# A change to a kernel

A Trainium2 kernel in Tile. Each change is traced through the code before it is run; then its result is given, and at the end why.

## The inputs

From the reference program:

~~~python
D_MODEL = 1024
BATCH = 1
SEQ = 256
DEPTH = 4
N_MIXERS = 3
N_A_LAYERS = (DEPTH + 2) // 3
N_B_LAYERS = (DEPTH + 1) // 3
N_C_LAYERS = DEPTH // 3
N_MOD = 9
D_FF = 2816
HEAD_DIM = 64
BLOCK = 128
NORM_EPS = 1e-6
DA_HEADS = D_MODEL // (2 * HEAD_DIM)
DA_V_DIM = 2 * HEAD_DIM
SUBLN_EPS = 1e-5
RW_HEADS = D_MODEL // HEAD_DIM
RW_DECAY_LORA = 64
RW_ICLR_LORA = 64
RW_GATE_LORA = 160
RW_LNX_EPS = 64e-5
SW_Q_HEADS = D_MODEL // HEAD_DIM
SW_KV_HEADS = 2
SW_GROUP = SW_Q_HEADS // SW_KV_HEADS
SW_WINDOW = 128
SW_Q_DIM = SW_Q_HEADS * HEAD_DIM
SW_KV_DIM = SW_KV_HEADS * HEAD_DIM
kernel_name = "hybrid_diffattn_rwkv7_swasink_macaron"
_first_inputs = setup_inputs
~~~

The reference program's inputs, by name, type and shape:

~~~text
x: float32 [1, 256, 1024]
c: float32 [1, 1024]
norm_g: float32 [4, 3, 1024]
ada_w: float32 [4, 1024, 9216]
ada_b: float32 [4, 9216]
ffn_w_in: float32 [4, 2, 1024, 5632]
ffn_w_out: float32 [4, 2, 2816, 1024]
da_w_qkv: float32 [2, 1024, 3072]
da_w_o: float32 [2, 1024, 1024]
da_q_norm_g: float32 [2, 64]
da_k_norm_g: float32 [2, 64]
da_lambda: float32 [2, 4, 64]
da_subln_g: float32 [2, 128]
rw_mu: float32 [1, 6, 1024]
rw_w_rkv: float32 [1, 3, 1024, 1024]
rw_w_o: float32 [1, 1024, 1024]
rw_decay_w0: float32 [1, 1024]
rw_decay_w1: float32 [1, 1024, 64]
rw_decay_w2: float32 [1, 64, 1024]
rw_iclr_a0: float32 [1, 1024]
rw_iclr_a1: float32 [1, 1024, 64]
rw_iclr_a2: float32 [1, 64, 1024]
rw_gate_g1: float32 [1, 1024, 160]
rw_gate_g2: float32 [1, 160, 1024]
rw_k_k: float32 [1, 1024]
rw_k_a: float32 [1, 1024]
rw_r_k: float32 [1, 16, 64]
rw_lnx_g: float32 [1, 1024]
rw_lnx_b: float32 [1, 1024]
sw_w_qkv: float32 [1, 1024, 1280]
sw_w_o: float32 [1, 1024, 1024]
sw_q_norm_g: float32 [1, 64]
sw_k_norm_g: float32 [1, 64]
sw_sinks: float32 [1, 16]
~~~

## The kernel

This version passes the check below. Parts that the changes do not touch are left out, as marked.

~~~python
import math
from contextlib import ExitStack
import numpy as np
import concourse.bass as bass
from concourse import mybir
F32 = mybir.dt.float32
F32R = mybir.dt.float32r
I32 = mybir.dt.int32
BF16 = mybir.dt.bfloat16
AF = mybir.ActivationFunctionType
ALU = mybir.AluOpType
AX = mybir.AxisListType
P = 128
D = 1024
T = 256
ND = 8
DEPTH = 4
PA, PB = 2, 9
DFF = 2816
NPAIR = DFF // 256
NEG = -1e30
RW_PAUSE = (0, 1, 1, 2, 0, 1, 2, 1, 1, 1, 1, 1, 1, 1, 1, 1, 1, 2, 1)
DA_PAUSE = (2, 1, 2, 2, 1, 2, 2)
SW_PAUSE = (1, 1, 1, 1, 0, 2)
RW_LAG, RW_V = 9, 5
DA_ORDER = "3a4b5c67d"
FF_ADA, MIX_ADA = 16, (8, 4, 4)
EXPM05 = math.exp(-0.5)
def lambda_init(layer):
    return 0.8 - 0.6 * math.exp(-0.3 * layer)
VEC = {}
def _vec_layout():
    off = 0
    def put(name, n):
        nonlocal off
        VEC[name] = (off, n)
        off += n
# ... lines 38 to 49 left out
NVEC = _vec_layout()
CON = {}
def _const_layout():
    off = 0
    for name, n in (("ident", 128), ("ones", 128), ("bo", 128), ("abo", 128), ("zmask", 128),
                    ("lev", 5 * 64), ("reset", 256), ("same", 128), ("cen", 128)):
        CON[name] = (off, n)
        off += n
    return off
NCON = _const_layout()
def _constants():
    c = np.zeros((P, NCON), np.float32)
    def put(name, a):
        o, n = CON[name]
        c[:, o:o + n] = a
# ... lines 65 to 68 left out
    same = (r // 64) == (q // 64)
# ... lines 70 to 72 left out
    put("zmask", np.concatenate([r < q, r <= q], 1))
    lev = []
    for l in range(5):
        b = 1 << l
        lev.append((r == q) | (r // (2 * b) == q // (2 * b)) & ((r // b) % 2 == 1) & ((q // b) % 2 == 0))
    put("lev", np.concatenate(lev, 1))
    put("same", same)
    put("cen", np.eye(P) - same / 64.0)
    put("reset", np.broadcast_to((np.arange(T) % 64 != 0)[None], (P, T)))
    return c
def _masks():
    i = np.arange(P)
    r, q = i[:, None], i[None, :]
    caus, prev = np.where(q <= r, 0.0, NEG), np.where(q > r, 0.0, NEG)
    return np.concatenate([np.eye(P), caus, prev, caus], 1).astype(np.float32)
def _cols(v):
    v = np.asarray(v)
    n = v.size // D
    return v.reshape(n, ND, P).transpose(2, 0, 1).reshape(P, n * ND)
def _swap(w):
    s = w.shape
    return w.reshape(s[:-1] + (s[-1] // P, 2, 64))[..., ::-1, :].reshape(s)
def _colunits(w):
    n = w.shape[1] // 256
    return np.ascontiguousarray(w.reshape(ND, P, n, 256).transpose(2, 1, 0, 3).reshape(n, P, 2048))
def _rowunits(w):
    n = w.shape[0] // 256
    return np.ascontiguousarray(w.reshape(n, 2, P, D).transpose(0, 2, 1, 3).reshape(n, P, 2048))
# ... lines 101 to 106 left out
    def put(name, a):
        off, n = VEC[name]
        v[:, off:off + n] = a
# ... lines 110 to 164 left out
_INS = ["xT", "cb", "vec", "con", "msk", "lam", "ada", "ffi", "ffo", "daqk", "dav", "dao", "swqk", "swv", "swo", "rwr", "rwo",
        "rwl1", "rwl1b", "rwl2", "zero"]
FULL = [(l, s) for l in range(DEPTH) for s in range(3)]
class Trunk:
    def __init__(self, tc, ctx, aps, plan):
        self.tc, self.nc, self.A, self.plan = tc, tc.nc, aps, plan
        e = ctx.enter_context
        self.cst = e(tc.tile_pool(name="cst", bufs=1))
        self.xp = e(tc.tile_pool(name="xp", bufs=9))
        self.sm = e(tc.tile_pool(name="sm", bufs=2))
        self.nrm = e(tc.tile_pool(name="nrm", bufs=2))
        self.hp = e(tc.tile_pool(name="hp", bufs=10))
        self.sl = e(tc.tile_pool(name="sl", bufs=4))
        self.pp = e(tc.tile_pool(name="pp", bufs=2, space=bass.MemoryType.PSUM))
        self.adp = None
        self.uid = 0
    def n(self, s):
        self.uid += 1
        return f"{s}_{self.uid}"
    def ps(self, tag):
        return self.pp.tile([P, 512], F32, tag="ps" + tag, name=self.n("ps" + tag))
    def slab(self, tag, shape=(P, 2048), dtype=F32):
        return self.sl.tile(list(shape), dtype, tag=tag, name=self.n(tag))
    def fetch(self, src, cols=2048):
        raw = self.slab("raw")
        self.nc.sync.dma_start(raw[:, :cols], src)
        return raw
    def load(self, src, cols=2048, raw=None, pool=False):
        nc = self.nc
        if raw is None:
            raw = self.fetch(src, cols)
        hi = self.slab("hi", dtype=F32R)
        lo = self.slab("lo", dtype=F32R)
        for o in range(0, cols, self.chunk):
            sl = slice(o, min(o + self.chunk, cols))
            nc.scalar.copy(hi[:, sl], raw[:, sl])
            eng = nc.gpsimd if pool else nc.vector
            eng.tensor_tensor(lo[:, sl], raw[:, sl], hi[:, sl].bitcast(F32), op=ALU.subtract)
        return hi, lo
    def ahead(self, aps, lead=4):
        todo, got = list(aps), []
        def unit(u):
            while todo and len(got) < u + lead:
                got.append(self.load(*todo.pop(0)))
            return got[u]
        return unit
    def mm3(self, out, whi, wlo, ahi, alo, start, stop):
        nc = self.nc
        nc.tensor.matmul(out, whi, ahi, start=start, stop=False, skip_group_check=True)
        nc.tensor.matmul(out, whi, alo, start=False, stop=False, skip_group_check=True)
        nc.tensor.matmul(out, wlo, ahi, start=False, stop=stop, skip_group_check=True)
    def setup(self):
        nc, A = self.nc, self.A
        cb = self.cst.tile([P, D], F32, name="cb")
# ... lines 219 to 221 left out
        self.vec = self.cst.tile([P, NVEC], F32, name="vec")
        nc.sync.dma_start(self.vec, A["vec"])
        self.con = self.cst.tile([P, NCON], F32, name="con")
        self.msk = self.cst.tile([P, 512], BF16, name="msk")
        o = CON["abo"][0]
        self.x = []
        for d in range(ND):
            t = self.xp.tile([P, T], F32, tag="x", name=self.n("x"))
# ... lines 230 to 239 left out
    def c(self, name):
        o, n = CON[name]
        return self.con[:, o:o + n]
    def v(self, name, i=0):
        o, n = VEC[name]
        return self.vec[:, o + i:o + i + 1]
    def ada_unit(self, tag=None):
# ... lines 247 to 252 left out
        elif self.adp is not None:
            w = self.adp.tile([P, 2048], F32, tag="ada", name=self.n("ada"))
# ... lines 255 to 257 left out
        if u == 0:
            self.ada_raw[(l, m)] = self.sm.tile([P, ND], F32, tag="modr", bufs=5, name=self.n("modr"))
# ... lines 260 to 265 left out
        if u == 0:
            self.mods_p[(l, m)] = self.sm.tile([P, ND], F32, tag="mod", bufs=12, name=self.n("mod"))
# ... lines 268 to 286 left out
    def ada(self, n):
        for _ in range(n):
            self.ada_unit()
    def pump(self, l, n):
        self.acc_p += self.rate[(l, 1)] / n
        k = int(self.acc_p + 1e-6)
        self.acc_p -= k
        self.ada(k)
    def mod(self, l, m):
        while (l, m) not in self.mods:
            self.ada_unit()
        return self.mods[(l, m)]
    def rsqrt(self, ps, n, scale, eps, pool, floor=None, later=False, more=None):
        nc = self.nc
        w, nk = n * 32, n
        n += 0 if more is None else more.shape[1]
        if nk:
            t = pool.tile([P, w], F32, tag=f"rsq{nk}", name=self.n("rsqt"))
            nc.vector.transpose(t, ps)
        m_ = self.sm.tile([P, n], F32, tag=f"rm{n}", bufs=3, name=self.n("rm"))
        m = m_[:, :nk]
        if more is not None:
            nc.vector.tensor_scalar(m_[:, nk:], more, scale, eps, op0=ALU.mult, op1=ALU.add)
        g = nc.gpsimd
        if nk:
            first = t.rearrange("p (j q) -> p j q", q=32)[:, :, 0]
            if floor is None:
                g.tensor_scalar(m, first, scale, eps, op0=ALU.mult, op1=ALU.add)
            else:
                g.tensor_scalar(m, first, scale, floor, op0=ALU.mult, op1=ALU.max)
        m = m_
        y = self.sm.tile([P, n], F32, tag=f"ry{n}", bufs=3, name=self.n("ry"))
        z = self.sm.tile([P, n], F32, tag=f"ru{n}", bufs=3, name=self.n("rz"))
        f = self.sm.tile([P, n], F32, tag=f"rf{n}", bufs=3, name=self.n("rf"))
        g.tensor_scalar(y.bitcast(I32), m.bitcast(I32), -0.5, float(0x5f3759df), op0=ALU.mult, op1=ALU.add)
        for i in range(2):
            g.tensor_tensor(z, y, y, op=ALU.mult)
            g.tensor_tensor(z, z, m, op=ALU.mult)
            if i == 0:
                g.tensor_scalar(f, z, -0.5, 1.5, op0=ALU.mult, op1=ALU.add)
            else:
                g.tensor_scalar(f, z, 0.375, -1.25, op0=ALU.mult, op1=ALU.add)
                g.tensor_tensor(f, f, z, op=ALU.mult)
                g.tensor_scalar(f, f, 1.875, 1.0, op0=ALU.add, op1=ALU.mult)
            g.tensor_tensor(y, f, y, op=ALU.mult)
        def fin():
            if not nk:
                return None, y
            r = pool.tile([P, w], F32, tag=f"rsq{nk}", name=self.n("rsq"))
            nc.vector.transpose(r, y[:, :nk].unsqueeze(2).to_broadcast([P, nk, 32]))
            return r if more is None else (r, y[:, nk:])
        return fin if later else fin()
    def stat_begin(self):
        self.ssum = None
    def stat_add(self, d):
        nc = self.nc
        rw = self.nxt is not None and self.nxt[1] == 1 and self.nxt[0] % 3 == 1
        last = 3 if rw else 5
        sq = self.nrm.tile([P, T], F32, tag="sq", bufs=3, name=self.n("sq"))
# ... lines 346 to 348 left out
        elif d <= last:
            if d == 1:
                s = self.nrm.tile([P, T], F32, tag="ssum", bufs=1, name=self.n("ssum"))
# ... lines 352 to 363 left out
    def rstd(self):
        if self.ssum is not None:
            self.stat = self.ps("c")
            for i, t in enumerate(self.ssum):
                self.nc.tensor.matmul(self.stat[:, :T], self.c("ones"), t, start=(i == 0), stop=(i == 2))
        return self.rsqrt(self.stat[:, :T], 8, 1.0 / D, 1e-6, self.nrm)
    def pre(self, d, nxt):
# ... lines 371 to 376 left out
        if d == 0:
            ss = self.sm.tile([P, 2, ND, 2], F32R, tag="shs", bufs=1, name=self.n("shs"))
# ... lines 379 to 386 left out
        h = self.hp.tile([P, 2, T + 2], F32R, tag="h", name=self.n("xh"))
# ... lines 388 to 392 left out
    def make_h(self, l, s, tp, keep=False):
# ... lines 394 to 398 left out
        for d in range(ND):
            ac, sc = a[:, d:d + 1], sh[:, d:d + 1]
            if keep:
                t = tp.tile([P, T], F32, tag="hfk", bufs=ND, name=self.n("hfk"))
# ... lines 403 to 406 left out
            t = tp.tile([P, T], F32, tag="t1", bufs=self.t1, name=self.n("xr"))
            nc.vector.scalar_tensor_tensor(t, self.x[d], ac, r, op0=ALU.mult, op1=ALU.mult)
            h = self.hp.tile([P, 2, T + 2], F32R, tag="h", name=self.n("h"))
# ... lines 410 to 418 left out
        src, n = (self.xh, T + 2) if raw else (hs, T)
# ... lines 420 to 429 left out
    def unraw(self, bank, out, tag="ub"):
        nc = self.nc
        b = self.sm.tile([P, 1], F32, tag=tag, bufs=4, name=self.n(tag))
        nc.scalar.copy(b, bank[:, T:T + 1])
        nc.vector.tensor_tensor(out, bank[:, :T], self.rs, op=ALU.mult)
        return b
    def split(self, pool, tag, bufs, src, sbuf=True):
        nc = self.nc
        w = T + 2 if tag == "h" else T
        t = pool.tile([P, 2, w], F32R, tag=tag, bufs=bufs, name=self.n(tag))[:, :, :T]
        nc.scalar.copy(t[:, 0], src)
        nc.vector.tensor_tensor(t[:, 1], src, t[:, 0].bitcast(F32), op=ALU.subtract)
        return t
    def accs(self):
        c = [self.ps("c"), self.ps("c")]
        return c + [self.ps("b"), self.ps("b")]
    def out_part(self, acc, w, acts, first, last, ds):
        hi = w[0].rearrange("p (k c) -> p k c", k=2)
        lo = w[1].rearrange("p (k c) -> p k c", k=2)
        for d in ds:
            o = acc[d // 2][:, (d % 2) * T:(d % 2 + 1) * T]
            for f in range(2):
                cs = slice(d * P, (d + 1) * P)
                self.mm3(o, hi[:, f, cs], lo[:, f, cs], acts[f][0], acts[f][1],
                         start=(first and f == 0 and d % 2 == 0), stop=(last and f == 1))
    def out_last(self, acc, w, acts, gate, first=False):
        for d in range(0, ND, 2):
            self.out_part(acc, w, acts, first, True, (d, d + 1))
            self.residual(acc, d, gate)
            self.residual(acc, d + 1, gate)
    def residual(self, acc, d, gate):
        nc = self.nc
        t = self.xp.tile([P, T], F32, tag="x", name=self.n("x"))
        nc.vector.scalar_tensor_tensor(t, acc[d // 2][:, (d % 2) * T:(d % 2 + 1) * T], gate[:, d:d + 1], self.x[d],
                                       op0=ALU.mult, op1=ALU.add)
        self.x[d] = t
        if self.nxt is not None:
            self.stat_add(d)
            if not (self.nxt[1] == 1 and self.nxt[0] % 3 == 1):
                self.pre(d, self.nxt)
    def project(self, w, u, hs, out, korder=False, ks=range(ND), fs=None, own=False):
        hi = w[0].rearrange("p (k c) -> p k c", k=ND)
        lo = w[1].rearrange("p (k c) -> p k c", k=ND)
        fs = range(u) if fs is None else fs
        korder = korder or len(ks) == 1
        for k, f in ([(k, f) for k in ks for f in fs] if korder else [(k, f) for f in fs for k in ks]):
            cs = slice(f * P, (f + 1) * P)
            self.mm3(out[f], hi[:, k, cs], lo[:, k, cs], hs[k][:, 0], hs[k][:, 1], start=(k == 0 and (own or f == 0)), stop=(k == ND - 1))
    def load_rest(self):
        o = self.con_rest
        if o:
            self.nc.sync.dma_start(self.con[:, o:], self.A["con"][:, o:])
            self.con_rest = 0
            raw = self.fetch(self.A["msk"], 512)
            self.nc.scalar.copy(self.msk, raw[:, :512])
    def ffn(self, l, s):
        nc, A = self.nc, self.A
        half = 0 if s == 0 else 1
        base = (l * 2 + half) * NPAIR
        self.t1 = 4
        with ExitStack() as c:
            hp = c.enter_context(self.tc.tile_pool(name=self.n("fh"), bufs=1))
            self.adp = c.enter_context(self.tc.tile_pool(name=self.n("ad"), bufs=2))
# ... lines 493 to 505 left out
            for j in range(NPAIR + 1):
                if j == 5:
                    self.load_rest()
                if j < NPAIR:
# ... lines 510 to 517 left out
                    g = hp.tile([P, 2, 2, T], F32R, tag="g", bufs=2, name=self.n("g"))
                    sil = hp.tile([P, 512], F32, tag="sil", bufs=2, name=self.n("sil"))
                    gf = hp.tile([P, 512], F32, tag="gf", bufs=2, name=self.n("gf"))
# ... lines 521 to 582 left out
    def scores(self, qp, kn, window):
        nc = self.nc
        m3 = self.sm.tile([P, 2, 3], F32, tag="m3", bufs=3, name=self.n("m3"))
        mx = self.sm.tile([P, 2, 2], F32, tag="mx", bufs=3, name=self.n("mx"))
# ... lines 587 to 601 left out
    def probT(self, mp, attn):
        nc = self.nc
        pt = self.ps("d")
        for b in range(3):
            nc.tensor.transpose(pt[:, b * P:(b + 1) * P], attn[:, b * P:(b + 1) * P], self.c("ident"))
        sb = mp.tile([P, 384], F32, tag="pt", bufs=self.npt, name=self.n("pt"))
        nc.scalar.copy(sb, pt[:, :384])
        return sb
    def qknorm(self, mp, qs, ks=()):
# ... lines 611 to 614 left out
        for i, k in enumerate(ks):
            sq = mp.tile([P, T], F32, tag="sqk", bufs=2, name=self.n("ksq"))
# ... lines 617 to 620 left out
        for i, q in enumerate(qs):
            sq = mp.tile([P, T], F32, tag="sqk", bufs=2, name=self.n("qsq"))
# ... lines 623 to 629 left out
        def done():
            rk, rq = fin()
            r8 = self.sm.tile([P, nq, 2, 2], F32, tag="r8", bufs=4, name=self.n("r8"))
            nc.gpsimd.tensor_scalar_mul(r8, rq.rearrange("p (q b c) -> p q b c", q=nq, b=2), 0.125)
            return r8, rk
        return done
    def zero_tiles(self, pool, shape, tag, n):
        r = []
        for _ in range(n):
            t = pool.tile(shape, F32, tag=tag, bufs=n, name=self.n(tag))
            self.nc.gpsimd.memset(t, 0.0)
            r.append(t)
        return r
    @staticmethod
    def step(active):
        for g in list(active):
            if next(g, None) is None:
                active.remove(g)
# ... lines 648 to 664 left out
    def diff(self, l):
# ... lines 666 to 669 left out
        with ExitStack() as c:
            mp = c.enter_context(self.tc.tile_pool(name=self.n("da"), bufs=2))
            qpads = self.zero_tiles(mp, [P, 2, T], "qp", 3)
            self.load_rest()
            lamt = mp.tile([P, 256], F32, tag="sqk", bufs=2, name=self.n("lam"))
            nc.sync.dma_start(lamt, A["lam"][j])
            lam = lamt.rearrange("p (a b c) -> p a b c", a=2, b=2)
            pr = mp.tile([P, 2, 64], F32, tag="sqk", bufs=2, name=self.n("lpr"))
            nc.vector.tensor_tensor(pr, lam[:, :, 0], lam[:, :, 1], op=ALU.mult)
            ls = self.sm.tile([P, 2], F32, tag="ls", name=self.n("ls"))
            nc.vector.tensor_reduce(ls, pr, axis=AX.X, op=ALU.add)
            nc.scalar.activation(ls, ls, AF.Exp)
            nlam = self.sm.tile([P, 1], F32, tag="nlam", name=self.n("nlam"))
            nc.vector.scalar_tensor_tensor(nlam, ls[:, 1:2], -li, ls[:, 0:1], op0=ALU.add, op1=ALU.subtract)
            subg = self.sm.tile([P, 1], F32, tag="subg", name=self.n("subg"))
# ... lines 685 to 696 left out
            def head(h, qs, ks, raw):
                if raw:
                    sb = mp.tile([P, 512], F32, tag="qk", bufs=2, name=self.n("qk"))
# ... lines 700 to 712 left out
                kn = mp.tile([P, T], F32, tag="t1", bufs=self.t1, name=self.n("kn"))
# ... lines 714 to 716 left out
                nm = self.sm.tile([P, 2, 2], F32, tag="nm", bufs=3, name=self.n("nm"))
                nc.vector.scalar_tensor_tensor(nm, mx, -1.0, r8, op0=ALU.mult, op1=ALU.mult)
                sums = self.sm.tile([P, 2, 2], F32, tag="sums", bufs=3, name=self.n("sums"))
                s = mp.tile([P, 2, 384], F32, tag="s", bufs=2, name=self.n("s"))
# ... lines 721 to 725 left out
                rs = self.sm.tile([P, 2, 2], F32, tag="rs", bufs=3, name=self.n("rs"))
# ... lines 727 to 743 left out
                on = mp.tile([P, T], F32, tag="t1", bufs=self.t1, name=self.n("on"))
                nc.scalar.copy(on, ob[:, :T])
                sq = mp.tile([P, T], F32, tag="osq", bufs=2, name=self.n("osq"))
# ... lines 747 to 759 left out
            for i, (kind, h) in enumerate(todo[n0:]):
# ... lines 761 to 768 left out
                else:
# ... lines 770 to 778 left out
                    vs = mp.tile([P, 2, T], F32, tag="v", bufs=2, name=self.n("v"))
# ... lines 780 to 783 left out
    def slide(self, l):
        nc, A = self.nc, self.A
        self.t1, self.npt = 6, 4
        with ExitStack() as c:
            mp = c.enter_context(self.tc.tile_pool(name=self.n("sw"), bufs=2))
# ... lines 789 to 795 left out
            for i in range(2):
                sb = mp.tile([P, 512], F32, tag="qk", bufs=2, name=self.n("qk"))
# ... lines 798 to 810 left out
            vf = mp.tile([P, T], F32, tag="t1", bufs=self.t1, name=self.n("vf"))
            nc.scalar.copy(vf, vb[:, :T])
            vs = mp.tile([P, 2, P], F32, tag="vs", bufs=1, name=self.n("vs"))
            outs, active, kns = [], [], []
            def vtok():
                yield 1
                vt = self.ps("d")
                for tt in range(2):
                    nc.tensor.transpose(vt[:, tt * P:(tt + 1) * P], vf[:, tt * P:(tt + 1) * P], self.c("ident"))
                nc.scalar.copy(vs, vt[:, :T].rearrange("p (t e) -> p t e", t=2))
            def pads(ft, q):
                qp = qpads[ft % 4]
                for hh in range(2):
                    ps_ = slice(hh * 64, hh * 64 + 64)
                    nc.scalar.activation(qp[ps_, hh], q[ps_], AF.Copy, scale=self.v("swqg")[ps_])
            def heads(ft, r8):
                g = ft // 4
                banks, mx = self.scores(qpads[ft % 4], kns[0][:, g], True)
                s = mp.tile([P, 2, 384], F32, tag="s", bufs=2, name=self.n("s"))
                nm = self.sm.tile([P, 2, 2], F32, tag="nm", bufs=3, name=self.n("nm"))
                sums = self.sm.tile([P, 2, 2], F32, tag="sums", bufs=3, name=self.n("sums"))
                es = self.sm.tile([P, 2, 2], F32, tag="es", bufs=3, name=self.n("es"))
# ... lines 833 to 842 left out
                rs = self.sm.tile([P, 2, 2], F32, tag="rs", bufs=3, name=self.n("rs"))
# ... lines 844 to 860 left out
            def pair(u, fin):
                yield from self.pause(SW_PAUSE[0])
                r8, rk = fin()
                if u == 0:
                    kn = mp.tile([P, 2, T], F32, tag="kns", bufs=1, name=self.n("kns"))
# ... lines 866 to 899 left out
    def pause(n):
        for _ in range(n):
            yield 1
    def rwkv(self, l):
        nc, A = self.nc, self.A
        self.t1 = 4
        with ExitStack() as c0:
            rp = c0.enter_context(self.tc.tile_pool(name=self.n("rk"), bufs=1))
            lw2 = rp.tile([P, 3, D], F32, name=self.n("lw2"))
            lr = rp.tile([P, 4, T], F32, name=self.n("lr"))
            hw = rp.tile([P, 24], F32, name=self.n("hw"))
# ... lines 911 to 914 left out
            with ExitStack() as c:
                ap = c.enter_context(self.tc.tile_pool(name=self.n("ra"), bufs=1))
# ... lines 917 to 919 left out
                def unit(u):
                    while units and len(got) < u + 3:
                        got.append(self.load(units.pop(0)))
                    return got[u]
                unit(0)
                o = VEC["mu"][0]
                omu = ap.tile([P, 48], F32, name=self.n("omu"))
                nc.vector.tensor_scalar(omu, self.vec[:, o:o + 48], -1.0, 1.0, op0=ALU.mult, op1=ALU.add)
                sh, a = self.mod(l, 3), self.mod(l, 4)
                pt = ap.tile([P, ND, T + 1], F32, name=self.n("pt"))
# ... lines 930 to 932 left out
                def mixed(i, d):
                    t = ap.tile([P, T], F32, tag="mix", bufs=4, name=self.n("mix"))
                    om = omu[:, i * 8 + d:i * 8 + d + 1]
                    if i < 3:
                        nc.scalar.activation(t, pt[:, d, 1:], AF.Identity, scale=om, bias=sh[:, d:d + 1])
                    else:
                        nc.gpsimd.tensor_scalar(t, pt[:, d, 1:], om, sh[:, d:d + 1], op0=ALU.mult, op1=ALU.add)
                    nc.vector.scalar_tensor_tensor(t, pt[:, d, :T], self.v("mu", i * 8 + d), t, op0=ALU.mult,
                                                   op1=ALU.add)
                    return t
                rkv = []
                for i in range(3):
# ... lines 945 to 960 left out
                    if i == 0:
                        l1 = self.slab("raw")
                        nc.sync.dma_start(l1, A["rwl1"])
                        l1b = ap.tile([P, T], F32, name=self.n("l1b"))
# ... lines 965 to 988 left out
    def rw_core(self, c, l, rkv, lw2, lr, hw, ms, unit):
        nc, A = self.nc, self.A
        bp = c.enter_context(self.tc.tile_pool(name=self.n("rb"), bufs=2))
        f1 = lambda tag, bufs=1: bp.tile([P, T], F32, tag=tag, bufs=bufs, name=self.n(tag))
        hd = [slice(0, 64), slice(64, 128)]
        bkpads = self.zero_tiles(bp, [P, 2, 4, P], "bkpad", 1)
        zls = [self.zero_tiles(bp, [P, 4, P], f"zl{i}", 2) for i in range(2)]
        ydiag = self.zero_tiles(bp, [P, 4, P], "yd", 2)
        wuvs = self.zero_tiles(bp, [P, 4, 2, P], "wuv", 3)
        gts = self.zero_tiles(bp, [P, 2, P], "gt", 2)
        ident = self.c("ident")
        zm = self.c("zmask").unsqueeze(1).to_broadcast([P, 4, P])
        lev = self.c("lev").rearrange("p (l c) -> p l c", l=5)
        g4 = lambda b: b.rearrange("p (u c) -> p u c", u=4)
        outs = []
        def id4(h):
            return ident[hd[h], hd[h]].unsqueeze(1).to_broadcast([64, 4, 64])
        def tile_gen(d):
            par = d % 2
            inv = "ca"[par]
            zl, yd, wuv, gt, bkpad = zls[par], ydiag[par], wuvs[d % 3], gts[par], bkpads[0]
            dc = slice(d * P, (d + 1) * P)
            rr, kr, vr = (t[:, d] for t in rkv)
            keep = self.slab("raw")
# ... lines 1013 to 1017 left out
            kk, sg, av, ip, k2, sq = (tmp[:, 512 + i * T:512 + (i + 1) * T] for i in range(6))
            c4 = lambda t: t.rearrange("p (c t) -> p c t", c=4)
            pz = self.ps("b")
            nc.tensor.matmul(pz[:, :T], lw2[:, 0, dc], lr[:, 0], start=True, stop=True)
            nc.tensor.matmul(pz[:, T:], lw2[:, 0, dc], lr[:, 1], start=True, stop=True)
            nc.scalar.activation(kk, kr, AF.Copy, scale=self.v("kk", d))
            nc.scalar.activation(sq, kk, AF.Square)
            nc.scalar.activation(sg, pz[:, :T], AF.Tanh, scale=0.5, bias=hw[:, d:d + 1])
            nc.scalar.activation(av, pz[:, T:], AF.Tanh, scale=0.5, bias=hw[:, 8 + d:9 + d])
            yield from self.pause(RW_PAUSE[0])
            st = self.ps("b")
            nc.tensor.matmul(st[:, :T], self.c("bo"), sq, start=True, stop=True)
            nc.scalar.activation(sg, sg, AF.Copy, scale=0.5, bias=0.5)
            fin = self.rsqrt(st[:, :T], 8, 64.0, 0.0, bp, floor=1e-24, later=True)
            nc.vector.tensor_tensor_scan(sg, self.c("reset"), sg, 0.0, op0=ALU.mult, op1=ALU.add)
            pf = bp.tile([P, 4, 65], F32, tag="pf", bufs=3, name=self.n("pf"))
# ... lines 1034 to 1044 left out
            for cc in range(2):
                q = hd[1 - cc]
                nc.gpsimd.memset(wuv[hd[cc], cc::2, 0, 64:128], 0.0)
                nc.gpsimd.memset(wuv[hd[cc], cc::2, 1, 0:64], 0.0)
                nc.scalar.copy(wuv[q, cc::2, 0, 64:128], t2[q, :, 64:128])
                nc.scalar.copy(wuv[q, cc::2, 1, 0:64], t2[q, :, 0:64])
            yield from self.pause(RW_PAUSE[1])
# ... lines 1052 to 1060 left out
            nc.vector.tensor_tensor(bko[:, :, 0::3], th(kk), th(ip), op=ALU.mult)
            bk4 = bk.rearrange("p (c n) -> p c n", c=4)
            for hh in range(2):
                nc.scalar.copy(bkpad[hd[hh], hh], bk4[hd[hh]])
            yield from self.pause(RW_PAUSE[3])
            for hh in range(2):
                b = self.ps("b")
                for ch in range(4):
                    nc.tensor.matmul(b[:, ch * P:(ch + 1) * P], bkpad[:, hh, ch], ar[:, :, ch], start=True, stop=True)
                nc.vector.tensor_tensor(zf[:, hh].rearrange("p c a t -> p c (a t)"), g4(b), zm, op=ALU.mult)
# ... lines 1071 to 1076 left out
            xi, wi = g4(work[:, 0:T]), g4(work[:, T:512])
            R, T1, T2 = (work[:, i * 512:(i + 1) * 512] for i in range(1, 4))
            zu = zf.rearrange("p h (t c) a n -> p (h t) c a n", c=2)
            zb, z5 = zl
            for h in range(2):
                nc.vector.tensor_tensor(zb[hd[h], :, hd[h]], zu[hd[h], :, h, 0], id4(h), op=ALU.add)
                q = slice(h * 64, h * 64 + 32)
                nc.gpsimd.tensor_copy(z5[q, :, h * 64 + 32:h * 64 + 64], zu[q, :, h, 0, 32:64])
            lv = lambda i: lev[:, i].unsqueeze(1).to_broadcast([P, 4, 64])
            def transposed():
                for h in range(2):
                    nc.vector.transpose(yd[hd[h], :, hd[h]], xi[hd[h]])
# ... lines 1089 to 1094 left out
            for ch in (0, 2, 1, 3):
                q, t = hd[ch % 2], ch // 2
                for hh in range(2):
                    vs = slice(64, 128) if hh == 0 else slice(0, 64)
                    nc.tensor.matmul(r4[q, t, hh, vs], zf[:, hh, ch, 0], wuv[:, ch, hh, vs], start=True, stop=True)
            nc.scalar.copy(R, rb)
            for h in range(2):
                nc.vector.transpose(xi[hd[h]], zb[hd[h], :, hd[h]])
            nc.vector.tensor_tensor(xi, xi, lv(0), op=ALU.mult)
            yield from self.pause(RW_PAUSE[6])
            transposed()
            yield from self.pause(RW_PAUSE[7])
            for i in range(1, 5):
                b = self.ps(inv)
                for u in range(4):
                    nc.tensor.matmul(b[:, u * 64:(u + 1) * 64], zb[:, u], xi[:, u], start=True, stop=True)
                nc.vector.tensor_tensor(wi, g4(b[:, :T]), lv(i), op=ALU.mult)
                yield from self.pause(RW_PAUSE[8])
                for u in range(4):
                    nc.tensor.matmul(b[:, T + u * 64:T + (u + 1) * 64], yd[:, u], wi[:, u], start=True, stop=True)
                nc.scalar.copy(xi, g4(b[:, T:]))
                yield from self.pause(RW_PAUSE[9])
                transposed()
                yield from self.pause(RW_PAUSE[10])
            bt = self.ps(inv)
            it = [(t * 2 + h, h * 2 + t) for t in range(2) for h in range(2)]
            for i, u in it:
                nc.tensor.matmul(bt[:, i * P:(i + 1) * P], yd[:, u], R[:, i * P:(i + 1) * P], start=(i == 0), stop=False,
                                 skip_group_check=True)
            nc.scalar.copy(T1, bt)
            yield from self.pause(RW_PAUSE[11])
            bz = self.ps(inv)
            for i, u in it:
                nc.tensor.matmul(bz[:, i * P:(i + 1) * P], z5[:, u], T1[:, i * P:(i + 1) * P], start=True, stop=True)
            nc.scalar.copy(T2, bz)
            yield from self.pause(RW_PAUSE[12])
            for i, u in it:
                nc.tensor.matmul(bt[:, i * P:(i + 1) * P], yd[:, u], T2[:, i * P:(i + 1) * P], start=False, stop=True,
                                 skip_group_check=True)
# ... lines 1134 to 1136 left out
            yield from self.pause(RW_PAUSE[13])
            gb = self.ps("d")
            for hh in range(2):
                for ch in (1, 2):
# ... lines 1141 to 1143 left out
            for hh in range(2):
                nc.vector.tensor_tensor(gt[hd[hh], :, hd[hh]], gb[hd[hh], :P].rearrange("p (c n) -> p c n", c=2),
                                        ident[hd[hh], hd[hh]].unsqueeze(1).to_broadcast([64, 2, 64]), op=ALU.add)
            hb = self.ps("d")
            for ch in range(3):
                nc.tensor.matmul(hb[:, ch * P:(ch + 1) * P], bkt[:, ch],
                                 wuv[:, ch].rearrange("p h c -> p (h c)")[:, 64:192], start=(ch == 0), stop=(ch == 0),
                                 skip_group_check=True)
            qb = self.ps("d")
            q4 = qb.rearrange("p (h c t) -> p h c t", h=2, c=4)
            for hh in range(2):
                for ch in range(4):
                    nc.tensor.matmul(q4[:, hh, ch], wuv[:, ch, hh], zf[:, hh, ch, 1], start=(hh == 0 and ch == 0),
                                     stop=(ch == 0), skip_group_check=True)
# ... lines 1158 to 1160 left out
            S = None
            for ch in range(3):
                if S is not None:
                    nc.tensor.matmul(hb[:, ch * P:(ch + 1) * P], gt[:, ch - 1], S, start=False, stop=True,
                                     skip_group_check=True)
                Sn = bp.tile([P, P], F32, tag="S", bufs=2, name=self.n("S"))
                nc.vector.scalar_tensor_tensor(Sn, hb[:, ch * P:(ch + 1) * P], pf[:, ch, 64:65], self.c("same"),
                                               op0=ALU.mult, op1=ALU.mult)
                S = Sn
                yield from self.pause(RW_PAUSE[14])
                for hh in range(2):
                    nc.tensor.matmul(q4[hd[1 - hh], hh, ch + 1], S[:, hd[hh]], c4(qq)[:, ch + 1], start=False, stop=True,
                                     skip_group_check=True)
# ... lines 1174 to 1176 left out
            yield from self.pause(RW_PAUSE[15])
            pm = self.ps("d")
            nc.tensor.matmul(pm[:, :T], self.c("cen"), oo, start=True, stop=True)
# ... lines 1180 to 1182 left out
            yield from self.pause(RW_PAUSE[16])
# ... lines 1184 to 1193 left out
            yield from self.pause(RW_PAUSE[17])
            yield from self.pause(RW_PAUSE[18])
# ... lines 1196 to 1201 left out
        def project_v(u):
            w = unit(8 + u)
            bank = self.ps("d")
            self.project(w, 2, ms, [bank[:, :T], bank[:, T:]])
            dst = rkv[2][:, 2 * u:2 * u + 2].rearrange("p d (t c n) -> p (d t) c n", t=2, c=2)
            src = bank.rearrange("p (q c n) -> p q c n", q=4, c=2)
            for cc in range(2):
                nc.scalar.copy(dst[:, :, cc], src[:, :, 1 - cc])
# ... lines 1210 to 1239 left out
def body(tc, aps, plan=FULL):
    with ExitStack() as ctx:
        Trunk(tc, ctx, aps, plan).run()
def kernel(**inputs):
# ... lines 1244 to 1249 left out
    for name in _INS:
        a = np.ascontiguousarray(data[name])
        arrays[f"in_{name}_dram"] = a
        aps[name] = nc.dram_tensor(f"in_{name}_dram", a.shape, mybir.dt.from_np(a.dtype), kind="ExternalInput").ap()
    aps["out"] = nc.dram_tensor("out_0_dram", (P, ND * T), F32, kind="ExternalOutput").ap()
# ... lines 1255 to 1260 left out
~~~

## The check

Each version is built for the chip and then run in the instruction-level simulator with its race detector on. The run must end, and the outputs must be finite and agree with the reference within bounds. A version can fail by a data race, a semaphore race, a deadlock, NaN or inf, wrong values, a read of memory that it has not written, or a refusal by the build. The simulator fills memory that was never written with NaN and refuses most reads of bytes that still belong to an earlier tile. Tile gives a tile its slot at its first write; tiles of one tag take their slots in the order in which the code first writes them, while other ready work may be reordered; a deadlock over slots is found when the kernel is built.

## Change 1, to the kernel above

~~~diff
--- before.py
+++ after.py
@@ -19,10 +19,10 @@
 DFF = 2816
 NPAIR = DFF // 256
 NEG = -1e30
-RW_PAUSE = (0, 1, 1, 2, 0, 1, 2, 1, 1, 1, 1, 1, 1, 1, 1, 1, 1, 2, 1)
+RW_PAUSE = (0, 1, 1, 2, 0, 1, 2, 1, 1, 1, 1, 1, 1, 1, 1, 2, 1)
 DA_PAUSE = (2, 1, 2, 2, 1, 2, 2)
 SW_PAUSE = (1, 1, 1, 1, 0, 2)
-RW_LAG, RW_V = 9, 5
+RW_LAG, RW_V = 8, 5
 DA_ORDER = "3a4b5c67d"
 FF_ADA, MIX_ADA = 16, (8, 4, 4)
 EXPM05 = math.exp(-0.5)
@@ -52,7 +52,7 @@
 def _const_layout():
     off = 0
     for name, n in (("ident", 128), ("ones", 128), ("bo", 128), ("abo", 128), ("zmask", 128),
-                    ("lev", 5 * 64), ("reset", 256), ("same", 128), ("cen", 128)):
+                    ("lev", 6 * 64), ("id64", 64), ("reset", 256), ("cen", 128)):
         CON[name] = (off, n)
         off += n
     return off
@@ -72,11 +72,11 @@
     r, q = (i % 64)[:, None], np.arange(64)[None, :]
     put("zmask", np.concatenate([r < q, r <= q], 1))
     lev = []
-    for l in range(5):
+    for l in range(6):
         b = 1 << l
         lev.append((r == q) | (r // (2 * b) == q // (2 * b)) & ((r // b) % 2 == 1) & ((q // b) % 2 == 0))
     put("lev", np.concatenate(lev, 1))
-    put("same", same)
+    put("id64", r == q)
     put("cen", np.eye(P) - same / 64.0)
     put("reset", np.broadcast_to((np.arange(T) % 64 != 0)[None], (P, T)))
     return c
@@ -991,22 +991,21 @@
         bp = c.enter_context(self.tc.tile_pool(name=self.n("rb"), bufs=2))
         f1 = lambda tag, bufs=1: bp.tile([P, T], F32, tag=tag, bufs=bufs, name=self.n(tag))
         hd = [slice(0, 64), slice(64, 128)]
-        bkpads = self.zero_tiles(bp, [P, 2, 4, P], "bkpad", 1)
-        zls = [self.zero_tiles(bp, [P, 4, P], f"zl{i}", 2) for i in range(2)]
-        ydiag = self.zero_tiles(bp, [P, 4, P], "yd", 2)
+        zls = [bp.tile([P, 4, 64], F32, tag="zl", bufs=2, name=self.n("zl")) for _ in range(2)]
         wuvs = self.zero_tiles(bp, [P, 4, 2, P], "wuv", 3)
-        gts = self.zero_tiles(bp, [P, 2, P], "gt", 2)
         ident = self.c("ident")
         zm = self.c("zmask").unsqueeze(1).to_broadcast([P, 4, P])
-        lev = self.c("lev").rearrange("p (l c) -> p l c", l=5)
+        lev = self.c("lev").rearrange("p (l c) -> p l c", l=6)
+        id64 = self.c("id64")
         g4 = lambda b: b.rearrange("p (u c) -> p u c", u=4)
         outs = []
-        def id4(h):
-            return ident[hd[h], hd[h]].unsqueeze(1).to_broadcast([64, 4, 64])
+        each = [(u, h) for u in (0, 2, 1, 3) for h in range(2)]
+        def across(u, h):
+            return h if u < 2 else 1 - h
         def tile_gen(d):
             par = d % 2
             inv = "ca"[par]
-            zl, yd, wuv, gt, bkpad = zls[par], ydiag[par], wuvs[d % 3], gts[par], bkpads[0]
+            zb, wuv = zls[par], wuvs[d % 3]
             dc = slice(d * P, (d + 1) * P)
             rr, kr, vr = (t[:, d] for t in rkv)
             keep = self.slab("raw")
@@ -1017,13 +1016,13 @@
             bk = tmp[:, :512]
             kk, sg, av, ip, k2, sq = (tmp[:, 512 + i * T:512 + (i + 1) * T] for i in range(6))
             c4 = lambda t: t.rearrange("p (c t) -> p c t", c=4)
-            pz = self.ps("b")
-            nc.tensor.matmul(pz[:, :T], lw2[:, 0, dc], lr[:, 0], start=True, stop=True)
-            nc.tensor.matmul(pz[:, T:], lw2[:, 0, dc], lr[:, 1], start=True, stop=True)
+            pz = [self.ps("b"), self.ps("b")]
+            for i in range(2):
+                nc.tensor.matmul(pz[i][:, :T], lw2[hd[i], 0, dc], lr[hd[i], i], start=True, stop=True)
             nc.scalar.activation(kk, kr, AF.Copy, scale=self.v("kk", d))
             nc.scalar.activation(sq, kk, AF.Square)
-            nc.scalar.activation(sg, pz[:, :T], AF.Tanh, scale=0.5, bias=hw[:, d:d + 1])
-            nc.scalar.activation(av, pz[:, T:], AF.Tanh, scale=0.5, bias=hw[:, 8 + d:9 + d])
+            nc.scalar.activation(sg, pz[0][:, :T], AF.Tanh, scale=0.5, bias=hw[:, d:d + 1])
+            nc.scalar.activation(av, pz[1][:, :T], AF.Tanh, scale=0.5, bias=hw[:, 8 + d:9 + d])
             yield from self.pause(RW_PAUSE[0])
             st = self.ps("b")
             nc.tensor.matmul(st[:, :T], self.c("bo"), sq, start=True, stop=True)
@@ -1044,8 +1043,6 @@
             t2 = tv[:, :T].rearrange("p (t c) -> p t c", t=2)
             for cc in range(2):
                 q = hd[1 - cc]
-                nc.gpsimd.memset(wuv[hd[cc], cc::2, 0, 64:128], 0.0)
-                nc.gpsimd.memset(wuv[hd[cc], cc::2, 1, 0:64], 0.0)
                 nc.scalar.copy(wuv[q, cc::2, 0, 64:128], t2[q, :, 64:128])
                 nc.scalar.copy(wuv[q, cc::2, 1, 0:64], t2[q, :, 0:64])
             yield from self.pause(RW_PAUSE[1])
@@ -1060,127 +1057,130 @@
             nc.vector.tensor_tensor(bko[:, :, 1:3], th(k2), th(ip), op=ALU.mult)
             nc.vector.tensor_tensor(bko[:, :, 0::3], th(kk), th(ip), op=ALU.mult)
             bk4 = bk.rearrange("p (c n) -> p c n", c=4)
+            yield from self.pause(RW_PAUSE[3])
+            bs = [self.ps("b"), self.ps("b")]
+            for ch in range(4):
+                for hh in range(2):
+                    nc.tensor.matmul(bs[hh][:, ch * P:(ch + 1) * P], bk4[hd[hh], ch], ar[hd[hh], :, ch], start=True,
+                                     stop=True)
             for hh in range(2):
-                nc.scalar.copy(bkpad[hd[hh], hh], bk4[hd[hh]])
-            yield from self.pause(RW_PAUSE[3])
-            for hh in range(2):
-                b = self.ps("b")
-                for ch in range(4):
-                    nc.tensor.matmul(b[:, ch * P:(ch + 1) * P], bkpad[:, hh, ch], ar[:, :, ch], start=True, stop=True)
-                nc.vector.tensor_tensor(zf[:, hh].rearrange("p c a t -> p c (a t)"), g4(b), zm, op=ALU.mult)
+                nc.vector.tensor_tensor(zf[:, hh].rearrange("p c a t -> p c (a t)"), g4(bs[hh]), zm, op=ALU.mult)
             yield from self.pause(RW_PAUSE[4])
             tb = self.ps("b")
             for ch in range(3):
                 nc.tensor.transpose(tb[:, ch * P:(ch + 1) * P], bk4[:, ch], ident)
             nc.scalar.copy(bkt, tb[:, :384].rearrange("p (c n) -> p c n", c=3))
             work = self.slab("hi")
-            xi, wi = g4(work[:, 0:T]), g4(work[:, T:512])
-            R, T1, T2 = (work[:, i * 512:(i + 1) * 512] for i in range(1, 4))
+            X, W, Y = (g4(work[:, i * T:(i + 1) * T]) for i in range(3))
+            R = work[:, 1024:1536]
             zu = zf.rearrange("p h (t c) a n -> p (h t) c a n", c=2)
-            zb, z5 = zl
             for h in range(2):
-                nc.vector.tensor_tensor(zb[hd[h], :, hd[h]], zu[hd[h], :, h, 0], id4(h), op=ALU.add)
-                q = slice(h * 64, h * 64 + 32)
-                nc.gpsimd.tensor_copy(z5[q, :, h * 64 + 32:h * 64 + 64], zu[q, :, h, 0, 32:64])
-            lv = lambda i: lev[:, i].unsqueeze(1).to_broadcast([P, 4, 64])
-            def transposed():
-                for h in range(2):
-                    nc.vector.transpose(yd[hd[h], :, hd[h]], xi[hd[h]])
+                nc.vector.tensor_tensor(zb[hd[h]], zu[hd[h], :, h, 0], id64[hd[h]].unsqueeze(1).to_broadcast([64, 4, 64]),
+                                        op=ALU.add)
+            lv = lambda i, n=4: lev[:, i].unsqueeze(1).to_broadcast([P, n, 64])
             yield from self.pause(RW_PAUSE[5])
             rb = self.ps("b")
             r4 = rb.rearrange("p (t h c) -> p t h c", t=2, h=2)
             for t in range(2):
                 nc.tensor.transpose(rb[:, t * T:(t + 1) * T].rearrange("p (s c) -> p s c", c=64)[:, 0::3],
                                     ar[:, 0, 2 * t:2 * t + 2].rearrange("p c t -> p (c t)"), ident)
-            for ch in (0, 2, 1, 3):
-                q, t = hd[ch % 2], ch // 2
+            for t in range(2):
                 for hh in range(2):
-                    vs = slice(64, 128) if hh == 0 else slice(0, 64)
-                    nc.tensor.matmul(r4[q, t, hh, vs], zf[:, hh, ch, 0], wuv[:, ch, hh, vs], start=True, stop=True)
+                    for cc in range(2):
+                        vs = slice(64, 128) if hh == 0 else slice(0, 64)
+                        ch, k = 2 * t + cc, hd[1 - cc]
+                        nc.tensor.matmul(r4[hd[cc], t, hh, vs], zf[k, hh, ch, 0], wuv[k, ch, hh, vs], start=True,
+                                         stop=True)
             nc.scalar.copy(R, rb)
-            for h in range(2):
-                nc.vector.transpose(xi[hd[h]], zb[hd[h], :, hd[h]])
-            nc.vector.tensor_tensor(xi, xi, lv(0), op=ALU.mult)
+            nc.vector.transpose(work[:, :T], zb.rearrange("p u c -> p (u c)"))
+            nc.vector.tensor_tensor(X, X, lv(0), op=ALU.mult)
             yield from self.pause(RW_PAUSE[6])
-            transposed()
+            b = [self.ps(inv), self.ps(inv)]
+            q2 = [t.rearrange("p (u c) -> p u c", u=8) for t in b]
+            def product(base, lhs, rhs, src, dst):
+                for u, h in each:
+                    i, o = src(u, h), dst(u, h)
+                    out = q2[u // 2][hd[o], base + u % 2]
+                    nc.tensor.matmul(out, lhs(u)[hd[i]], rhs(u)[hd[i]], start=True, stop=True)
+            home = lambda u, h: h
+            at = lambda t: lambda u: t[:, u]
+            product(0, at(X), lambda u: id64, home, across)
+            for j in range(2):
+                nc.scalar.copy(Y[:, 2 * j:2 * j + 2], q2[j][:, 0:2])
             yield from self.pause(RW_PAUSE[7])
-            for i in range(1, 5):
-                b = self.ps(inv)
-                for u in range(4):
-                    nc.tensor.matmul(b[:, u * 64:(u + 1) * 64], zb[:, u], xi[:, u], start=True, stop=True)
-                nc.vector.tensor_tensor(wi, g4(b[:, :T]), lv(i), op=ALU.mult)
+            for i in range(1, 6):
+                product(0, at(zb), at(X), home, across)
+                for j in range(2):
+                    nc.vector.tensor_tensor(W[:, 2 * j:2 * j + 2], q2[j][:, 0:2], lv(i, 2), op=ALU.mult)
                 yield from self.pause(RW_PAUSE[8])
-                for u in range(4):
-                    nc.tensor.matmul(b[:, T + u * 64:T + (u + 1) * 64], yd[:, u], wi[:, u], start=True, stop=True)
-                nc.scalar.copy(xi, g4(b[:, T:]))
+                if i < 5:
+                    product(2, at(Y), at(W), across, home)
+                product(4, at(W), at(Y), across, across if i < 5 else home)
+                if i < 5:
+                    for j in range(2):
+                        nc.scalar.copy(X[:, 2 * j:2 * j + 2], q2[j][:, 2:4])
+                for j in range(2):
+                    nc.scalar.copy(Y[:, 2 * j:2 * j + 2], q2[j][:, 4:6])
                 yield from self.pause(RW_PAUSE[9])
-                transposed()
-                yield from self.pause(RW_PAUSE[10])
             bt = self.ps(inv)
-            it = [(t * 2 + h, h * 2 + t) for t in range(2) for h in range(2)]
-            for i, u in it:
-                nc.tensor.matmul(bt[:, i * P:(i + 1) * P], yd[:, u], R[:, i * P:(i + 1) * P], start=(i == 0), stop=False,
-                                 skip_group_check=True)
-            nc.scalar.copy(T1, bt)
-            yield from self.pause(RW_PAUSE[11])
-            bz = self.ps(inv)
-            for i, u in it:
-                nc.tensor.matmul(bz[:, i * P:(i + 1) * P], z5[:, u], T1[:, i * P:(i + 1) * P], start=True, stop=True)
-            nc.scalar.copy(T2, bz)
-            yield from self.pause(RW_PAUSE[12])
-            for i, u in it:
-                nc.tensor.matmul(bt[:, i * P:(i + 1) * P], yd[:, u], T2[:, i * P:(i + 1) * P], start=False, stop=True,
-                                 skip_group_check=True)
+            for t in range(2):
+                for hh in range(2):
+                    for h in range(2):
+                        i, u = t * 2 + hh, hh * 2 + t
+                        nc.tensor.matmul(bt[hd[h], i * P:(i + 1) * P], Y[hd[h], u], R[hd[h], i * P:(i + 1) * P],
+                                         start=True, stop=True)
             tv = bt.rearrange("p (t h c) -> p t h c", t=2, h=2)
             nc.scalar.copy(wuv[hd[0], 0::2], tv[hd[0]])
             nc.vector.tensor_copy(wuv[hd[1], 1::2], tv[hd[1]])
-            yield from self.pause(RW_PAUSE[13])
+            yield from self.pause(RW_PAUSE[10])
             gb = self.ps("d")
-            for hh in range(2):
-                for ch in (1, 2):
+            for ch in (1, 2):
+                for hh in range(2):
                     ws = slice(0, 64) if hh == 0 else slice(64, 128)
                     nc.tensor.matmul(gb[hd[hh], (ch - 1) * 64:ch * 64], wuv[:, ch, hh, ws], bkt[:, ch, hd[hh]],
                                      start=True, stop=True)
-            for hh in range(2):
-                nc.vector.tensor_tensor(gt[hd[hh], :, hd[hh]], gb[hd[hh], :P].rearrange("p (c n) -> p c n", c=2),
-                                        ident[hd[hh], hd[hh]].unsqueeze(1).to_broadcast([64, 2, 64]), op=ALU.add)
+            gt = bp.tile([P, 2, 64], F32, tag="gt", bufs=2, name=self.n("gt"))
+            nc.vector.tensor_tensor(gt, gb[:, :P].rearrange("p (c n) -> p c n", c=2),
+                                    id64.unsqueeze(1).to_broadcast([P, 2, 64]), op=ALU.add)
             hb = self.ps("d")
             for ch in range(3):
-                nc.tensor.matmul(hb[:, ch * P:(ch + 1) * P], bkt[:, ch],
-                                 wuv[:, ch].rearrange("p h c -> p (h c)")[:, 64:192], start=(ch == 0), stop=(ch == 0),
-                                 skip_group_check=True)
+                for hh in range(2):
+                    vs = slice(64, 128) if hh == 0 else slice(0, 64)
+                    nc.tensor.matmul(hb[hd[hh], ch * 64:(ch + 1) * 64], bkt[:, ch, hd[hh]], wuv[:, ch, hh, vs],
+                                     start=(ch == 0), stop=(ch == 0), skip_group_check=True)
             qb = self.ps("d")
             q4 = qb.rearrange("p (h c t) -> p h c t", h=2, c=4)
             for hh in range(2):
                 for ch in range(4):
-                    nc.tensor.matmul(q4[:, hh, ch], wuv[:, ch, hh], zf[:, hh, ch, 1], start=(hh == 0 and ch == 0),
-                                     stop=(ch == 0), skip_group_check=True)
+                    for m in range(2):
+                        nc.tensor.matmul(q4[hd[m], hh, ch], wuv[:, ch, hh, hd[m]], zf[:, hh, ch, 1],
+                                         start=(hh == 0 and ch == 0), stop=(ch == 0), skip_group_check=True)
             qq = f1("qq")
             for hh in range(2):
                 nc.vector.tensor_tensor(c4(qq)[hd[hh]], ar[hd[hh], 1], q4[hd[hh], hh], op=ALU.add)
             S = None
             for ch in range(3):
                 if S is not None:
-                    nc.tensor.matmul(hb[:, ch * P:(ch + 1) * P], gt[:, ch - 1], S, start=False, stop=True,
-                                     skip_group_check=True)
-                Sn = bp.tile([P, P], F32, tag="S", bufs=2, name=self.n("S"))
-                nc.vector.scalar_tensor_tensor(Sn, hb[:, ch * P:(ch + 1) * P], pf[:, ch, 64:65], self.c("same"),
-                                               op0=ALU.mult, op1=ALU.mult)
+                    for hh in range(2):
+                        nc.tensor.matmul(hb[hd[hh], ch * 64:(ch + 1) * 64], gt[hd[hh], ch - 1], S[hd[hh]], start=False,
+                                         stop=True, skip_group_check=True)
+                Sn = bp.tile([P, 64], F32, tag="S", bufs=2, name=self.n("S"))
+                nc.scalar.activation(Sn, hb[:, ch * 64:(ch + 1) * 64], AF.Copy, scale=pf[:, ch, 64:65])
                 S = Sn
-                yield from self.pause(RW_PAUSE[14])
+                yield from self.pause(RW_PAUSE[11])
                 for hh in range(2):
-                    nc.tensor.matmul(q4[hd[1 - hh], hh, ch + 1], S[:, hd[hh]], c4(qq)[:, ch + 1], start=False, stop=True,
-                                     skip_group_check=True)
+                    nc.tensor.matmul(q4[hd[1 - hh], hh, ch + 1], S[hd[hh]], c4(qq)[hd[hh], ch + 1], start=False,
+                                     stop=True, skip_group_check=True)
             oo = f1("oo", 2)
             for hh in range(2):
                 nc.scalar.copy(c4(oo)[hd[1 - hh]], q4[hd[1 - hh], hh])
-            yield from self.pause(RW_PAUSE[15])
+            yield from self.pause(RW_PAUSE[12])
             pm = self.ps("d")
             nc.tensor.matmul(pm[:, :T], self.c("cen"), oo, start=True, stop=True)
             sq = f1("gsq")
             nc.scalar.activation(sq, pm[:, :T], AF.Square)
             nc.scalar.copy(oo, pm[:, :T])
-            yield from self.pause(RW_PAUSE[16])
+            yield from self.pause(RW_PAUSE[13])
             pv = self.ps("d")
             nc.tensor.matmul(pv[:, :T], self.c("bo"), sq, start=True, stop=True)
             fin = self.rsqrt(pv[:, :T], 8, 1.0, 64e-5, bp, later=True)
@@ -1191,8 +1191,8 @@
             tt = f1("gsq")
             for cc in range(2):
                 nc.vector.tensor_tensor(c4(tt)[:, cc::2], c4(vr)[:, 1 - cc::2], c4(pb[:, :T])[:, cc::2], op=ALU.mult)
-            yield from self.pause(RW_PAUSE[17])
-            yield from self.pause(RW_PAUSE[18])
+            yield from self.pause(RW_PAUSE[15])
+            yield from self.pause(RW_PAUSE[16])
             rn = fin()
             nc.vector.scalar_tensor_tensor(oo, oo, self.v("lnxg", d), rn, op0=ALU.mult, op1=ALU.mult)
             nc.vector.scalar_tensor_tensor(oo, oo, self.v("lnxb", d), tt, op0=ALU.add, op1=ALU.add)
~~~

### Trace

1. The hunks.
- `RW_PAUSE` drops from 19 to 17 entries and `RW_LAG` goes from 9 to 8. The indices used run to 16.
- The constants: `lev` has 6 levels, `id64` is new, `same` is gone.
- `bkpad`, `ydiag`, `gts` and `z5` go. `zb` becomes an unzeroed [P,4,64] tile, tag "zl", bufs 2.
- `pz` and `bs` each take two "b" banks, with K=64 matmuls from `hd[i]`.
- The `wuv` memsets are removed.
- `r4` matmuls read K=64 from `hd[1 - cc]` into the one bank `rb`.
- The inversion holds two `inv` banks and uses `product`.
- `bt` is filled by K=64, M=64 matmuls, and `bz`, `T1`, `T2` go.
- `gb` is reordered, `gt` is [P,2,64], `hb` and `q4` are written per half, and `S` is [P,64].

2. Constants and first writes. `NCON` changes by +64 +64 −128 = 0. `same` is still computed for `cen`, and its one printed reader `self.c("same")` is removed. `zb[hd[h]]` is written for h = 0 and 1, so all 128 partitions are written before `nc.vector.transpose(work[:, :T], zb...)`. `X`, `W`, `Y` take columns 0..767 of `work` and `R` takes 1024..1535, with no overlap. SBUF use shrinks.

3. `pz`. The old matmul contracted 128 rows of `lw2[:, 0, dc]` against `lr[:, i]`. The new one contracts only `hd[i]`. This is equal only if `lr[:, 0]` is zero on 64..127 and `lr[:, 1]` is zero on 0..63. The lines that write `lr` are left out. The two row tiles go to `pz[0]` and `pz[1]`, two live tiles and so two banks. `bs[hh]` likewise has one row tile per bank, and it matches the old zero padding of `bkpad`.

4. PSUM slots. The pool has bufs=2 for tags a, b, c and d, which makes 8 banks. For d=0 the inversion takes both "c" slots, and `bt = self.ps(inv)` waits for `b[0]` to be released after the last `Y` copy, which does not depend on `bt`. Tile d+2 uses the same tag and is written later in code order if the lag separates them. From the `b` allocation to `bt` there are pauses 7 + 5×(8, 9) = 11 steps, against 2×8 = 16 steps of lag. The driver lines are left out. The printed counts show no cycle.

5. The rule for row tiles. The Trainium skill, "PSUM — Partial Sum Buffer", states that different row tiles cannot access one bank at the same time. It also states that two TensorE writes from different row tiles of one tiling mode into one bank × quadrant were measured to collide. Tile gives two TensorE instructions queue order only. The row tile is the start partition of `lhsT` and `rhs`. The question for each shared bank is whether two row tiles of one tiling mode, with no wait between them, write the same output partitions.

6. `r4` in `rb`. With cc=0 the operands come from `hd[1]` (row 64) and the output goes to `hd[0]`. With cc=1 they come from row 0 and go to `hd[1]`. Each quadrant sees only one 64-row tile. The transposes just before are full-array and write other columns. `bt` maps row `hd[h]` to output `hd[h]`, so it is clean per quadrant too.

7. `product`, within one call. The bank is `u // 2`.
- `home`→`across`: bank 0 (u=0,1) has row h → output h, and bank 1 (u=2,3) has row h → output 1−h.
- `across`→`home`: bank 0 has h→h, and bank 1 has row 1−h → output h.
- In each case a bank × quadrant is fed by one row tile, and in bank 1 output half o comes from row 1−o.

8. `product`, consecutive calls, i=1. `product(2, at(Y), at(W), across, home)` is followed at once by `product(4, at(W), at(Y), across, across)`. Both read the same `W` and `Y`, already waited for, and write different columns. No other engine's access lies between them, so no semaphore separates them.
- Bank 1, first call, order `each` = (0,0),(0,1),(2,0),(2,1),(1,0),(1,1),(3,0),(3,1). Entry (3,0) has row 64 → partitions 0..63, and entry (3,1) has row 0 → partitions 64..127, columns (2+1)·64 = 192..255.
- Second call: (0,0) and (0,1) go to bank 0. Then (2,0) has i = o = 1, row 64 → partitions 64..127 of bank 1, columns 256..319. Entry (2,1) has row 0 → partitions 0..63.
- So bank 1, partitions 64..127, gets a write from row tile 0 and, three matmuls later, a write from row tile 64. Only queue order stands between them. The same holds for partitions 0..63.
- This recurs for i=1..4. At i=5 the single call is `across`→`home`, behind the wait on `W`.

9. Does program order close step 8? The Trainium skill, "TensorE: Matmul & The Clock Gate", states that matmuls start and end in order, but that matmuls in distinct row groups run concurrently with starts about 4 ns apart. The two matmuls in between are one more pair of disjoint tiles. (3,1) uses tile (0,64) and (2,0) uses tile (64,64). No printed line makes (2,0) wait for (3,1) to complete. The bank conflict stands.

10. `wuv` without memsets. After tile d, `wuv[hd[0], 0::2]` and `wuv[hd[1], 1::2]` hold results in all columns. Tile d+3 overwrites only the `q = hd[1 - cc]` half with v. The `r4` matmuls read `wuv[k, ...]` with k = `hd[1 - cc]` only, so the stale half is skipped. That half is fully rewritten from `bt` before `gb`, `hb` and `qb` read all 128 rows.

11. Accumulation bits. In `hb`, ch=0 has start on each half, which clears the bits of disjoint quadrant pairs. ch=1 and ch=2 overwrite on clear bits, and the `gt` matmuls then add. In `qb`, (hh=0, ch=0) starts m=0 and m=1 separately, to the same effect. The `gt`/`S` matmuls map h→h, and the late `q4` matmuls map row hh → `hd[1 - hh]`. Both wait on `S` from ScalarE. `AF.Copy` with a pointer scale has the same form as the `kk` line, and `pf[:, ch, 64:65]` is [P,1] in SBUF.

12. Inversion values. `zb` minus the identity is strictly upper triangular. The 32×32 block transpose masked by `lv(0)` keeps only diagonal blocks, so X is correct at level 0. Y = Xᵀ is placed across. W = mask(zbᵀX), X' = YᵀW = XW and Y' = WᵀY = (XW)ᵀ. Level 5 brings in the 32-block coupling that `z5` carried. The last Y lands at home, which matches `Y[hd[h], u]` in `bt`. No value fault shows.

13. Weighing. Values, first writes and space close on printed lines, with `lr` and the driver unseen. The fault left is step 8: two row tiles write bank 1 × the same quadrants with no wait. It lies in program order on every schedule and is met at d=0, i=1. The forecast is a PSUM bank conflict reported as a data race.

Verdict before the run: it fails with a data race (chance of passing: 30 in 100).

### Result

The version failed with a data race.

~~~text
PsumBankConflict: PSUM bank conflict (core 0): PE WRITE(psc_1323_10240) and the earlier PE WRITE(psc_1323_10240) both use PSUM bank 0, partitions 64-95, and nothing orders them: the earlier instruction is PE instruction #6275 and engine PE is only synchronized with PE instructions through #6262. PSUM collision: two Tensor Engine matmuls from different row tiles (stationary operands at SBUF partitions 0 and 64, tiling mode 64x64) write the same PSUM bank quadrant (partitions 64-127 and 64-127) without ordering. The PE array runs different row tiles of one tiling mode concurrently; on trn2 this is NRT error 1004 (PSUM_COLLISION) at 4 or more fp32 columns per matmul and silently wrong sums at 1-2 columns.
Prior Instruction I-10315 :  PE Matmult out=[dt.float32@psc_1323_10240_set+32960:[[512, 64], [1, 64]]] in=[dt.float32@hi_1316_10159_set+448:[[2048, 64], [1, 64]], dt.float32@hi_1316_10159_set+704:[[2048, 64], [1, 64]]] start_tensor_calc=True stop_tensor_calc=True tile_size=(64, 64) tile_position=(0, 64) 
Current Instruction I-10318 :  PE Matmult out=[dt.float32@psc_1323_10240_set+33024:[[512, 64], [1, 64]]] in=[dt.float32@hi_1316_10159_set+131712:[[2048, 64], [1, 64]], dt.float32@hi_1316_10159_set+131456:[[2048, 64], [1, 64]]] start_tensor_calc=True stop_tensor_calc=True tile_size=(64, 64) tile_position=(64, 64) 
~~~

## Trying a fix

Step 8 found it: for `i < 5`, I-10315 is the base-2 product's entry (3,1), columns 192 to 255, row tile 0. I-10318 is the base-4 product's (2,0), columns 256 to 319, row tile 64. Both write `q2[1]`, partitions 64-127, without a wait.

~~~diff
--- before.py
+++ after.py
@@ -1101,5 +1101,5 @@
                 for u, h in each:
                     i, o = src(u, h), dst(u, h)
-                    out = q2[u // 2][hd[o], base + u % 2]
+                    out = q2[int(i != o)][hd[o], base + (u if base == 4 else u % 2)]
                     nc.tensor.matmul(out, lhs(u)[hd[i]], rhs(u)[hd[i]], start=True, stop=True)
             home = lambda u, h: h
@@ -1121,5 +1121,5 @@
                         nc.scalar.copy(X[:, 2 * j:2 * j + 2], q2[j][:, 2:4])
                 for j in range(2):
-                    nc.scalar.copy(Y[:, 2 * j:2 * j + 2], q2[j][:, 4:6])
+                    nc.scalar.copy(Y[:, 2 * j:2 * j + 2], q2[j if i == 5 else 0][:, 4 + 2 * j:6 + 2 * j])
                 yield from self.pause(RW_PAUSE[9])
             bt = self.ps(inv)
~~~

`q2[0]` now receives only row h to output h, and `q2[1]` only row h to output 1-h, so each quadrant keeps one row tile. The base-4 products use groups 4 to 7; at `i == 5` the last two lie in `q2[1]`, where the copy reads them. No bank or SBUF space is added. The unseen contents of `lr`, the unseen driver and later values never reached remain the risk. Chance of passing: 82 in 100.

The patched version passed the check.

The pass confirms that the patch cures the conflict for the simulator, and that nothing later fails; it was not run on a chip. No wait is added between the two products. All base-4 products with `i < 5` now share `q2[0]`, so the spread of their outputs over two banks is given up, and nothing else of the change. The two edits depend on each other and were tested together. The contents of `lr` and the driver lines stay unseen.

## Why change 1 failed

The rule comes from the message and from the Trainium skill, "PSUM — Partial Sum Buffer": two row tiles of one tiling mode may not write one bank × quadrant unordered. A chip would raise the error if they overlap (not run). Before the change, the inversion's matmuls took all 128 rows, so they had one row tile. In the patched version two row tiles still share a bank on different quadrants. The vendor text quoted there forbids a shared bank, so the pass does not settle that on a chip.

The trace in hindsight. Step 8 decided it, by following the matmuls across two consecutive calls of `product`. Step 9 gave the tile positions that the message then printed.

Step 13's "d=0, i=1" is likely but unconfirmed: the name `psc` shows only an even d. Step 3 (`lr`) and step 4 (the driver lag) rested on left-out lines. The patched version leaves the `pz` lines and `RW_LAG` as the change set them and passed, which settles both doubts for the simulator. The twin conflict of step 8 on partitions 0..63 is not in the message, and the same choice of bank by `i != o` removes it.

To carry over. When full-array matmuls are split into row tiles that share PSUM banks, list the (operand start partition, output partitions, bank) of every matmul across consecutive calls with no wait between them, not only within one call. Any bank × quadrant that receives writes from two different row tiles of one tiling mode with no wait between them can collide.
